# A change to a kernel

A Trainium2 kernel in raw Bass. Each change is traced through the code before it is run; then its result is given, and at the end why.

## The inputs

From the reference program:

~~~python
D_MODEL = 1024
BATCH = 1
SEQ = 512
DEPTH = 1
D_MIX = D_MODEL
D_S5 = D_MIX // 2
S5_GROUP = 16
N_S5_GROUPS = D_S5 // S5_GROUP
S5_STATE = 64
D_GDN = D_MIX - D_S5
GDN_HEAD_DIM = 128
N_GDN_HEADS = D_GDN // GDN_HEAD_DIM
CONV_WIDTH = 4
CHUNK = 64
D_IN = D_S5 + 4 * D_GDN + 2 * N_GDN_HEADS
N_EXPERT_GROUPS = 4
EXPERTS_PER_GROUP = 8
N_EXPERTS = N_EXPERT_GROUPS * EXPERTS_PER_GROUP
TOP_K_IN_GROUP = 2
D_EXPERT = D_MODEL // 4
N_MOD = 6
EPS = 1e-6
DEPTH_2 = 2
N_META = 16
BLOCK = 128
PAD = BLOCK - N_META
D_RNN = D_MODEL
LRU_BLOCKS = 8
LRU_BS = D_RNN // LRU_BLOCKS
LRU_C = 8.0
CONV_A = 4
N_Q_HEADS = 16
N_KV_HEADS = 2
HEAD_DIM = 64
Q_PER_KV = N_Q_HEADS // N_KV_HEADS
WINDOW = 128
Q_DIM = N_Q_HEADS * HEAD_DIM
KV_DIM = N_KV_HEADS * HEAD_DIM
EVEN_IN = 2 * D_RNN + Q_DIM + 2 * KV_DIM
EVEN_MIX = D_RNN + Q_DIM
D_SSM = 2 * D_MODEL
SSD_HEADDIM = 64
SSD_HEADS = D_SSM // SSD_HEADDIM
SSD_GROUPS = 8
SSD_HPG = SSD_HEADS // SSD_GROUPS
SSD_STATE = 128
CONV_C = 4
def setup_inputs(seed=0):
    out = dict(first_inputs(seed))
    for name, value in second_inputs(seed + 1).items():
        if name != "x":
            out[name + "_2"] = value
    return out
def setup_inputs(seed=0):
    import zlib
    import numpy as np
    out = dict(_drawn_inputs(seed))
    spreads = {}
    factors = {'norm1_g': 3.403,
     'lam_re': 64.0,
     'log_step': 101.464,
     's5_b_re': 158.568,
     's5_b_im': 150.832,
     's5_c_re': 167.456,
     's5_c_im': 157.536,
     'w_glu': 2.837,
     'b_glu': 64.0,
     'gdn_norm_g': 3.889,
     'l0_lru_b_a_2': 33.578,
     'l0_lru_b_x_2': 8.0,
     'l0_ffn_conv_b_2': 5.375,
     'l1_ssm_conv_b_2': 7.726,
     'l1_ffn_conv_b_2': 8.0,
     'norm2_g': 6.214,
     'lam_im': 35.304}
    for name, (base, spread) in spreads.items():
        noise = np.random.default_rng([zlib.crc32(name.encode()), seed]).standard_normal(out[name].shape)
        drawn = base * np.exp(spread * noise) if base else spread * noise
        out[name] = jnp.asarray(drawn.astype(out[name].dtype))
    for name, factor in factors.items():
        out[name] = (out[name] * factor).astype(out[name].dtype)
    return out
~~~

## The kernel

This version passes the check below. Parts that the changes do not touch are left out, as marked.

~~~python
from contextlib import ExitStack
import numpy as np
import concourse.bass as bass
from concourse import mybir
F32 = mybir.dt.float32
I32 = mybir.dt.int32
U32 = mybir.dt.uint32
ALU = mybir.AluOpType
ACT = mybir.ActivationFunctionType
AX = mybir.AxisListType.X
P = 128
WORK = 30720
# ... lines 13 to 29 left out
MSTEPS = [0, 0] + 7 * [0, 1, 0] + [1]
MSLOTS = 6
MPAIR, MWHICH, MSLOT, MBEFORE, MLOADS = [], [], [], [], []
for _s, _over in enumerate(MSTEPS):
    _n = MSTEPS[:_s].count(_over)
    MPAIR.append(EXPERTS // 2 + _n if _over else _n)
    for _e in range(2):
# ... lines 37 to 41 left out
        MLOADS.append(sum(1 for _i, _t in enumerate(MSLOT) if _t == _slot and not MSTEPS[_i // 2]))
# ... lines 43 to 54 left out
WSLOTS = 4
# ... lines 56 to 105 left out
def shape_constants():
# ... lines 107 to 125 left out
    put("grp_rank", np.broadcast_to(GROUPS - np.arange(GROUPS, dtype=np.float32), (P, GROUPS)))
    put("exp_rank", np.broadcast_to(EXPERTS - np.arange(EXPERTS, dtype=np.float32), (P, EXPERTS)))
    put("row", i.astype(np.float32))
    put("pick", np.broadcast_to((np.arange(2 * SSD_G - 1) == SSD_G - 1).astype(np.float32), (P, 2 * SSD_G - 1)))
    put("col", np.broadcast_to(np.arange(P, dtype=np.float32), (P, P)))
# ... lines 131 to 135 left out
def program(nc, a):
    with ExitStack() as ctx:
# ... lines 138 to 140 left out
        def sem(name):
            if name not in sems:
                sems[name] = ctx.enter_context(nc.semaphore(name))
            return sems[name]
# ... lines 145 to 155 left out
        ps = ctx.enter_context(nc.psum_tensor("ps", [P, 8, 512], F32))
        def at(off, *shape):
            n = int(np.prod(shape))
            v = work[:, off:off + n]
            if len(shape) == 1:
                return v
            names = " ".join(f"d{i}" for i in range(len(shape)))
            return v.rearrange(f"p ({names}) -> p {names}", **{f"d{i}": s for i, s in enumerate(shape)})
# ... lines 164 to 233 left out
        r32 = [at(R0 + 144 + 128 * n, CHUNKS, EXPERTS) for n in range(6)]
        r4 = [at(R0 + 912 + 16 * n, CHUNKS, GROUPS) for n in range(4)]
        r1 = [rs[:, 64 + 4 * n:64 + 4 * (n + 1)] for n in range(12)]
        e32 = [at(R0 + 1024 + 32 * n, EXPERTS) for n in range(6)]
        slots = at(R0 + 1216, 2 * CHUNKS)
        slot_n = [at(R0 + 1224 + 8 * n, 2 * CHUNKS) for n in range(2)]
        orank = at(R0 + 1240, OVER)
        move_f = at(R0 + 864, 2, len(MSTEPS))
        over_id = rs[:, 0:OVER].bitcast(U32)
        move = rs[:, 16:16 + 2 * len(MSTEPS)].bitcast(U32).rearrange("p (t s) -> p t s", t=2)
        moe = at(12288, CHUNKS, D)
        yk = at(4096, CHUNKS, 2, D)
        rows_in = nc.dram_tensor("rows_in", (SEQ, D), F32).ap()
        rows_out = nc.dram_tensor("rows_out", (2 * SEQ, D), F32).ap()
        wdt = at(29860, DT, SSD_H)
        mix0 = at(0, 2 * LRU, T2)
        q_fm = at(8448, Q_TILES, T2)
        k_fm = at(12672, 2, T2)
        v_fm = at(13728, T2)
        v_tok = at(14256, len(CH2), P)
        g_lru, x_lru, r_lru, i_lru, a_lru, t_lru = [at(14900 + 2 * T2 * n, 2, T2) for n in range(6)]
        w_lru = at(21300, 2, LRU, P)
        lam8 = sb("lam8", 4, LRU)
        prob = at(23360, 3, 2, 2 + META + 2 * P)
        prob_t = at(25008, 2, 2, 3 * P)
        stat = at(26544, 3, 3, 2)
        m_out = at(16900, DT, T2)
        prod = at(0, FF, T2)
        gact = at(21200, T2)
        uact = at(21800, T2)
        pad = [tmp[:, b, 0:T2 + 3] for b in range(2)]
        z2 = at(0, SSD_X, T2)
        xbc = at(8448, SSD_X + 2 * SSD_G, T2)
# ... lines 267 to 279 stand in the diff
        groot = rs[0:SSD_G, :]
        block = ctx.enter_context(nc.Block())
        @block.sync
        def _(sp):
            def load_unit(n, slot, waits=True):
                if waits:
                    name, count = ENDED[n - WSLOTS]
                    sp.wait_ge(sem(name), count)
                sp.dma_start(ring[:, slot, :], a["stream"][n]).then_inc(sem(f"unit_loaded{slot}"), 16)
            def stream_first(stage):
                n0, units = U0[stage], dict((s[0], s[1]) for s in STAGES)[stage]
                for n in range(n0, n0 + min(WSLOTS, units)):
                    load_unit(n, n % WSLOTS, n >= WSLOTS)
            def stream_rest(stage):
                n0, units = U0[stage] + WSLOTS, dict((s[0], s[1]) for s in STAGES)[stage] - WSLOTS
                trips = max(units, 0) // WSLOTS
                if trips > 1 and stage != "in1":
                    per = ENDED[n0][1] - ENDED[n0 - WSLOTS][1]
                    with sp.Fori(0, trips) as i:
                        for j in range(WSLOTS):
                            slot = (n0 + j) % WSLOTS
                            sp.wait_ge(sem("tile_done"), i * per + ENDED[n0 + j - WSLOTS][1])
                            sp.dma_start(ring[:, slot, :], a["stream"][i * WSLOTS + (n0 + j)]
                                         ).then_inc(sem(f"unit_loaded{slot}"), 16)
                else:
                    trips = 0
                for n in range(n0 + trips * WSLOTS, n0 + units):
                    load_unit(n, n % WSLOTS)
            sp.dma_start(par[:, :], a["params"]).then_inc(sem("inputs_loaded"), 16)
            sp.dma_start(con[:, :], a["consts"]).then_inc(sem("inputs_loaded"), 16)
            sp.dma_start(h[:, :, META:T2], a["x_fm"]).then_inc(sem("inputs_loaded"), 16)
            stream_first("mod1")
# ... lines 312 to 345 left out
            for s in range(3, len(MSTEPS)):
                if not MSTEPS[s]:
# ... lines 348 to 351 left out
            sp.wait_ge(sem("dn_done"), len(MSTEPS))
            for n in range(U0["in0"] + 1, U0["in0"] + WSLOTS):
                load_unit(n, n % WSLOTS)
            for p in range(2):
                sp.wait_ge(sem(f"rows_stored{p}"), 16 * (len(MSTEPS) // 2))
# ... lines 357 to 375 left out
        def _(pe):
# ... lines 377 to 392 left out
            def sums(count, k, first, last, ncols, half_cols, ready=None):
                pe.wait_ge(sem("squares_ready"), count)
# ... lines 395 to 403 left out
            def mod_unit(n, t0, tiles, bank):
                unit_wait(n)
                row = t0 // 2
                for kk in range(4):
                    for odd in range(2):
                        for half in range(2):
                            b, quad = 8 * odd + 4 * half + kk, 32 * (2 * odd + half)
                            m = pe.matmul(ps[quad:quad + 32, bank, 0:P], cz[:, 4 * half + kk, 31 - row:63 - row],
# ... lines 412 to 414 left out
            def mod_turned(count, bank):
                pe.wait_ge(sem("mod_copied"), count)
                pe.transpose(ps[:, bank, 256:256 + P], modrow, ident).then_inc(sem("mod_turned"), 1)
# ... lines 418 to 482 left out
            for c in range(CHUNKS):
# ... lines 484 to 486 left out
                bank = 4 + 2 * (c % 2)
                for hd in range(HEADS):
                    o = slice(hd * P, (hd + 1) * P)
                    pe.transpose(ps[:, bank, o], qkv[:, 4 + hd, tok], ident)
                    m = pe.transpose(ps[:, bank + 1, o], qkv[:, 8 + hd, tok], ident)
# ... lines 492 to 494 left out
                for hd in range(HEADS):
                    m = pe.matmul(ps[:, 2, hd * P:(hd + 1) * P], gate[:, 4 * c + hd:4 * c + hd + 1].broadcast_to([P, P]),
# ... lines 497 to 500 left out
                for hd in range(HEADS):
# ... lines 502 to 504 left out
                    m = pe.matmul(ps[:, 3, o], beta[:, 4 * c + hd:4 * c + hd + 1].broadcast_to([P, P]), ident,
# ... lines 506 to 603 left out
            for n in range(2 * CHUNKS):
                m = pe.matmul(ps[:, 7, 0:2 * len(MSTEPS)], slot_row[:, n, :],
# ... lines 606 to 615 left out
            def gate_up(s):
                p = s % 2
                pe.wait_ge(sem("xt_read"), s + 1)
                for n in (2 * s, 2 * s + 1):
                    if MSTEPS[s]:
                        pe.wait_ge(sem(f"over_loaded{n % 2}"), 16 * (MSTEPS[:s].count(1) + 1))
                    else:
                        pe.wait_ge(sem(f"gu_loaded{MSLOT[n]}"), 16 * MLOADS[n])
                if s >= 2:
                    pe.wait_ge(sem("hidden_ready"), s - 1)
                for k in range(DT):
                    for e in range(2):
                        m = pe.matmul(ps[64 * e:64 * e + 64, p, :], xbt[p][:, k, 64 * e:64 * e + 64],
                                      mw[MSLOT[2 * s + e]][:, k * 512:(k + 1) * 512],
                                      start=(k == 0), stop=(k == DT - 1), tile_position=(0, 64 * e))
                m.then_inc(sem("gu_done"), 1)
            def hidden_turned(s):
                pe.wait_ge(sem("hidden_ready"), s + 1)
                if s:
                    pe.wait_ge(sem("ht_read"), s)
                for k in range(2):
                    m = pe.transpose(ps[:, 4, k * P:(k + 1) * P], h_b[:, s % 2, k * P:(k + 1) * P], ident)
                m.then_inc(sem("ht_done"), 1)
            def down(s):
                pe.wait_ge(sem("ht_read"), s + 1)
                if not MSTEPS[s]:
                    for n in (2 * s, 2 * s + 1):
                        pe.wait_ge(sem(f"dn_loaded{MSLOT[n]}"), 16 * MLOADS[n])
                if s:
                    pe.wait_ge(sem("dn_read"), s)
                for half in range(2):
                    for k in range(2):
                        for e in range(2):
                            w0 = 2 * UNIT + k * D + 512 * half
                            m = pe.matmul(ps[64 * e:64 * e + 64, 5 + half, :], ht_b[:, k, 64 * e:64 * e + 64],
                                          mw[MSLOT[2 * s + e]][:, w0:w0 + 512],
                                          start=(k == 0), stop=(k == 1), tile_position=(0, 64 * e))
                m.then_inc(sem("dn_done"), 1)
            rows_turned(0)
# ... lines 655 to 666 stand in the diff
                    pe.wait_ge(sem("moe_added"), k - 1)
                for c in range(CHUNKS):
                    m = pe.transpose(ps[:, k % 2, c * P:(c + 1) * P], moe[:, c, k * P:(k + 1) * P], ident)
                m.then_inc(sem("moe_turned"), 1)
            norm_sums(2, False)
            norm_sums(3, True)
            q0, n0 = Q0["in0"], U0["in0"]
            u2 = [u[:, k, :] for k in range(DT)]
            def in0(t):
                if t % 2 == 0:
                    unit_wait(n0 + t // 2)
                out_tile(q0 + t, n0 + t // 2, 8 * (t % 2), u2, T2, q0 + t + 1, None if t else 3 * DT)
            def lru_gates(i):
                pe.wait_ge(sem("lru_conv"), i + 1)
                if i == 0:
                    pe.wait_ge(sem("lru_loaded"), 32)
                if i:
                    pe.wait_ge(sem("lru_sig"), i)
                for n in range(2):
                    for s in range(2):
                        m = pe.matmul(ps[:, 4 + 2 * n + s, 0:HALF], w_lru[:, n, i, :],
                                      x_lru[:, i % 2, s * HALF:(s + 1) * HALF], start=True, stop=True)
                m.then_inc(sem("lru_gates"), 1)
            for i in range(LRU):
                in0(2 * i)
                in0(2 * i + 1)
                if i:
                    lru_gates(i - 1)
            for t in range(2 * LRU, 2 * LRU + Q_TILES + 3):
                in0(t)
                if t == 2 * LRU:
                    lru_gates(LRU - 1)
# ... lines 699 to 881 left out
            m.then_inc(sem("csum_done"), 1)
            pe.wait_ge(sem("csum_read"), 2)
            pe.wait_ge(sem("ssm_silu"), 2 * SSD_X)
            SSD = [(c, g) for c in range(len(CH2)) for g in range(SSD_G)]
            def ssd_in(n):
                c, g = SSD[n]
                lo, cnt = CH2[c]
                tok = slice(lo, lo + cnt)
                if n >= 2:
                    pe.wait_ge(sem("ssd_decay"), n - 1)
                    pe.wait_ge(sem("ssd_dve"), n - 1)
                b = 2 * (n % 2)
                for e in range(4):
                    pe.transpose(ps[:, b, P * e:P * e + cnt], cs2[0:cnt, c, 4 * g + e:4 * g + e + 1].broadcast_to([cnt, P]),
                                 ident[0:cnt, 0:cnt])
                B, C = xbc[:, SSD_X + g, tok], xbc[:, SSD_X + SSD_G + g, tok]
                pe.matmul(ps[0:cnt, b + 1, 0:cnt], B, C, start=True, stop=True)
                pe.transpose(ps[0:cnt, b + 1, P:2 * P], B, ident)
                for e in range(2):
                    m = pe.transpose(ps[0:cnt, b + 1, (2 + e) * P:(3 + e) * P], xbc[:, 2 * g + e, tok], ident)
                m.then_inc(sem("ssd_in_done"), 1)
            def ssd_out(n):
                c, g = SSD[n]
                lo, cnt = CH2[c]
                pe.wait_ge(sem("ssd_dve"), n + 1)
                pe.wait_ge(sem("ssd_pool"), n + 1)
                if n >= 2:
                    pe.wait_ge(sem("ssd_out_read"), n - 1)
                if c:
                    pe.wait_ge(sem("st2_ready"), n - SSD_G + 1)
                for pair in range(2):
                    for part in range(2 if c else 1):
# ... lines 914 to 925 stand in the diff
                cnt, (bank, col) = CH2[c][1], gsum[c]
                pe.wait_ge(sem("group_squares"), n + 1)
                for e in range(2):
                    m = pe.matmul(ps[0:SSD_G, bank, col:col + cnt], ccol("pick", SSD_G - 1 - g, SSD_G),
                                  gsq[n % 2][:, e, 0:cnt], start=(g == 0 and e == 0), stop=(g == SSD_G - 1 and e == 1))
                m.then_inc(sem("group_sums"), 1)
            ssd_in(0)
            for n in range(len(SSD) + 4):
                if n + 1 < len(SSD):
                    ssd_in(n + 1)
                if 1 <= n <= len(SSD):
                    ssd_out(n - 1)
                if n >= 4:
                    group_sums(n - 4)
            pe.wait_ge(sem("group_inverse"), 1)
            pe.wait_ge(sem("ssd_out_read"), len(SSD))
            for g in range(SSD_G):
                if g >= 2:
                    pe.wait_ge(sem("mix2_ready"), 2 * (g - 1))
                for s in range(2):
                    m = pe.matmul(ps[:, 4 + 2 * (g % 2) + s, 0:HALF], ident[0:SSD_G, g:g + 1].broadcast_to([SSD_G, P]),
                                  groot[:, s * HALF:(s + 1) * HALF], start=True, stop=True)
                m.then_inc(sem("group_spread"), 1)
            out_product("out2", [xbc[:, k, :] for k in range(SSD_X)], ("mix2_ready", SSD_X), 8)
            ffn("up2", "down2", 10, 8 * DT)
        @block.scalar
        def _(act):
            def norm_squares(n, src, ready, count0, ncols):
                for k in range(DT):
                    s, v = ready(k)
                    act.wait_ge(sem(s), v)
                    if SQ0[n] + k >= 2:
# ... lines 958 to 1061 left out
                act.wait_ge(sem("squares_used"), 16 + c - 1)
                act.activation(sq[:, c % 2, 0:SEQ], ps[:, 6, :], ACT.Square).then_inc(sem("squares_ready"), 1)
                act.activation(o_gdn[:, :, c * P:(c + 1) * P], ps[:, 6, :].rearrange("p (h n) -> p h n", h=HEADS),
                               ACT.Copy).then_inc(sem("o_read"), 1)
                if c:
                    out_root(c - 1)
            out_root(CHUNKS - 1)
            norm_squares(1, lambda k: h[:, k, META:T2], lambda k: ("tile_read", Q0["out1"] + k + 3), 0, SEQ)
            norm_root(1, SEQ)
            for c in range(CHUNKS):
                for s in range(2):
                    act.wait_ge(sem("xtok_done"), 2 * c + s + 1)
                    act.activation(xtok[:, c, 512 * s:512 * (s + 1)], ps[:, 2 + s, :], ACT.Copy
                                   ).then_inc(sem("xtok_read"), 1)
                act.wait_ge(sem("xtok_read"), 2 * c + 2)
                act.dma_start(rows_in[P * c:P * (c + 1), :], xtok[:, c, :]).then_inc(sem("xtok_stored"), 16)
            act.wait_ge(sem("choice_arg"), 1)
            act.activation(r4[1], r4[1], ACT.Exp).then_inc(sem("choice_exp"), 1)
            act.wait_ge(sem("choice_arg"), 2)
            act.activation(r1[6], r1[6], ACT.Exp).then_inc(sem("choice_exp"), 1)
            def rows_out_of_psum(s):
                act.wait_ge(sem("xt_done"), s + 1)
                if s >= 2:
                    act.wait_ge(sem("gu_done"), s - 1)
                act.activation(xbt[s % 2].rearrange("p k n -> p (k n)").rearrange("p (s n) -> p s n", s=2), ps[:, 2:4, :],
                               ACT.Copy).then_inc(sem("xt_read"), 1)
            def gate_silu(s):
                act.wait_ge(sem("gu_done"), s + 1)
                if s >= 2:
                    act.wait_ge(sem("hidden_ready"), s - 1)
                act.activation(silu_b[:, s % 2, :], ps[:, s % 2, 0:D_EXPERT], ACT.Silu).then_inc(sem("silu_ready"), 1)
            rows_out_of_psum(0)
# ... lines 1094 to 1103 stand in the diff
            act.activation(lam8[:, 2, :], lam8[:, 2, :], ACT.Ln).then_inc(sem("softplus_ln"), 1)
            norm_squares(2, lambda k: h[:, k, META:T2], lambda k: ("moe_added", k + 1), 0, SEQ)
            norm_root(2, SEQ)
            act.wait_ge(sem("weights_loaded"), WEIGHTS)
            norm_squares(3, lambda k: h[:, k, :], lambda k: ("normed", 2 * DT + k + 1), 0, T2)
            norm_root(3, T2)
            q0 = Q0["in0"]
            def tile_copy(q, out, func=ACT.Copy, scale=1.0):
                act.wait_ge(sem("tile_done"), q + 1)
                act.activation(halves(out), pair2(q), func, scale=scale).then_inc(sem("tile_read"), 1)
            def lru_functions(i):
                b = i % 2
                act.wait_ge(sem("lru_gates"), i + 1)
                if i >= 2:
                    act.wait_ge(sem("lru_out"), i - 1)
                act.activation(halves(r_lru[:, b, :]), ps[:, 4:6, 0:HALF], ACT.Sigmoid, bias=pcol("b_a", i))
                act.activation(halves(i_lru[:, b, :]), ps[:, 6:8, 0:HALF], ACT.Sigmoid, bias=pcol("b_x", i)
                               ).then_inc(sem("lru_sig"), 1)
                act.drain()
                act.activation(a_lru[:, b, :], r_lru[:, b, :], ACT.Exp, scale=lam8[:, 0, i:i + 1])
                act.activation(t_lru[:, b, :], r_lru[:, b, :], ACT.Tanh, scale=lam8[:, 3, i:i + 1]
                               ).then_inc(sem("lru_decay"), 1)
                act.wait_ge(sem("lru_square"), i + 1)
                act.activation(t_lru[:, b, :], t_lru[:, b, :], ACT.Sqrt).then_inc(sem("lru_root"), 1)
            for i in range(LRU):
                if i >= 2:
                    act.wait_ge(sem("lru_out"), i - 1)
                tile_copy(q0 + 2 * i, g_lru[:, i % 2, :], ACT.Gelu_apprx_tanh)
                if i >= 2:
                    act.wait_ge(sem("lru_conv"), i - 1)
                else:
                    act.wait_ge(sem("pads_ready"), 2)
# ... lines 1136 to 1283 left out
            act.activation(tail2, tail2, ACT.Exp)
# ... lines 1285 to 1293 left out
            for n in range(len(SSD) + 3):
                if n < len(SSD):
# ... lines 1296 to 1298 left out
                    if n >= 2:
                        act.wait_ge(sem("ssd_out_done"), n - 1)
                    bank = ps[:, 2 * b, :].rearrange("p (h n) -> p h n", h=4)
                    d = decay2[b][0:cnt, :, 0:cnt]
                    for e in range(4):
                        act.activation(d[:, e, :], bank[0:cnt, e, 0:cnt], ACT.Relu, scale=-1.0,
                                       bias=cs2[0:cnt, c, 4 * g + e:4 * g + e + 1])
                    if c:
                        act.activation(eg2[b][:, :, 0:cnt], bank[:, :, 0:cnt], ACT.Exp).then_inc(sem("ssd_eg"), 1)
# ... lines 1308 to 1312 left out
            for c, (lo, cnt) in enumerate(CH2):
                bank, col = gsum[c]
                m = act.activation(groot[:, lo:lo + cnt], ps[0:SSD_G, bank, col:col + cnt], ACT.Sqrt,
# ... lines 1316 to 1325 left out
        def _(dve):
            def ts(out, x, s1, s2, op0, op1=None):
                return dve.tensor_scalar(out, x, s1, s2, op0, op1) if op1 is not None else dve.tensor_scalar(out, x, s1, None, op0)
            def tt(out, x, y, op):
                return dve.tensor_tensor(out, x, y, op)
# ... lines 1331 to 1414 left out
            wide = lambda x: x.unsqueeze(2).broadcast_to([P, S5_TILES, 32])
# ... lines 1416 to 1442 left out
            for tab, size in ((fine, 32), (coarse, 16)):
# ... lines 1444 to 1446 left out
                while n < size:
                    dve.drain()
                    wc, ws = (S(x).unsqueeze(2).broadcast_to([P, S5_TILES, n]) for x in (15, 16))
# ... lines 1450 to 1472 left out
            for j in range(S5_TILES):
# ... lines 1474 to 1490 left out
                rho = s5s[:, 6, j:j + 1].broadcast_to([P, SEQ])
# ... lines 1492 to 1519 left out
            per_head = lambda x: x.unsqueeze(1).broadcast_to([P, CHUNKS, HEADS])
# ... lines 1521 to 1553 left out
            for c in range(CHUNKS):
                per_tok = lambda x: x[:, 4 * c:4 * c + 4].unsqueeze(2).broadcast_to([P, HEADS, P])
                all_heads = lambda x: x.unsqueeze(1).broadcast_to([P, HEADS, P])
# ... lines 1557 to 1563 left out
                bank = 4 + 2 * (c % 2)
                tt(kb_g[:, c], heads(bank), per_tok(bcs), mul)
                tt(k_tail[:, c], heads(bank), per_tok(etail), mul)
                tt(v_b[:, c], heads(bank + 1), per_tok(beta), mul).then_inc(sem("turned_read"), 1)
# ... lines 1568 to 1579 left out
            unit = ident.unsqueeze(1).broadcast_to([P, HEADS, P])
# ... lines 1581 to 1629 left out
            over = lambda x, n: x.unsqueeze(2).broadcast_to([P, CHUNKS, n])
            const = lambda name, n: ccol(name, 0, n).unsqueeze(1).broadcast_to([P, CHUNKS, n])
# ... lines 1632 to 1646 left out
            eight = lambda x: x.unsqueeze(3).broadcast_to([P, CHUNKS, GROUPS, 8])
# ... lines 1648 to 1683 left out
            tt(ocmp, e32[2].unsqueeze(1).broadcast_to([P, OVER, EXPERTS]),
               ccol("exp_rank", 0, OVER).unsqueeze(2).broadcast_to([P, OVER, EXPERTS]), add)
            dve.drain()
            tt(r32[2], ps[:, 1, 0:128].rearrange("p (c n) -> p c n", c=CHUNKS),
               e32[5].unsqueeze(1).broadcast_to([P, CHUNKS, EXPERTS]), add)
# ... lines 1689 to 1696 left out
            tt(r32[0], r32[0], e32[0].unsqueeze(1).broadcast_to([P, CHUNKS, EXPERTS]), mul)
# ... lines 1698 to 1708 left out
            nst = len(MSTEPS)
            by_slot = lambda x, n: x.unsqueeze(2).broadcast_to([P, 2 * CHUNKS, n])
            steps_at = lambda lo, n: ccol("col", lo, n).unsqueeze(1).broadcast_to([P, 2 * CHUNKS, n])
            ts(slot_n[0], slots, 1.0 / P, None, mul)
            dve.drain()
            tt(slot_ge[:, :, 1:nst], by_slot(slot_n[0], nst - 1), steps_at(1, nst - 1), ALU.is_ge)
            dve.drain()
            dve.tensor_reduce(slot_n[1], slot_ge[:, :, 1:nst], AX, add)
            dve.drain()
            stt(slots, slot_n[1], -float(P), slots, mul, add)
            tt(slot_ge, by_slot(slot_n[1], nst), steps_at(0, nst), ALU.is_equal)
            dve.drain()
            tt(slot_row, by_slot(slots, P), steps_at(0, P), ALU.is_equal)
            tt(slot_is[:, :, 0, :], slot_ge, by_slot(ccol("tok_at", 0, 2 * CHUNKS), nst), mul)
            tt(slot_is[:, :, 1, :], slot_ge, by_slot(ccol("out_at", 0, 2 * CHUNKS), nst), mul)
            dve.drain().then_inc(sem("slots_ready"), 1)
            dve.wait_ge(sem("places_done"), 2)
            ts(move_f, ps[:, 7, 0:2 * nst].rearrange("p (t s) -> p t s", t=2), float(NOWHERE), None, add)
            dve.drain()
            dve.tensor_copy(move, move_f).then_inc(sem("moves_ready"), 1)
            def hidden(s):
                dve.wait_ge(sem("silu_ready"), s + 1)
                if s >= 2:
                    dve.wait_ge(sem("ht_done"), s - 1)
                tt(h_b[:, s % 2, :], silu_b[:, s % 2, :], ps[:, s % 2, D_EXPERT:], mul).then_inc(sem("hidden_ready"), 1)
            def hidden_out_of_psum(s):
                dve.wait_ge(sem("ht_done"), s + 1)
                if s:
                    dve.wait_ge(sem("dn_done"), s)
                dve.tensor_copy(ht_b, ps[:, 4, 0:2 * P].rearrange("p (k n) -> p k n", k=2)).then_inc(sem("ht_read"), 1)
            def rows_ready(s):
                dve.wait_ge(sem("dn_done"), s + 1)
                if s >= 2:
                    dve.wait_ge(sem(f"rows_stored{s % 2}"), 16 * (s // 2))
                dve.tensor_copy(yb[s % 2].rearrange("p (s n) -> p s n", s=2), ps[:, 5:7, :]).then_inc(sem("dn_read"), 1)
# ... lines 1744 to 1752 stand in the diff
            log1p_args(L(3), L(0), L(1)).then_inc(sem("softplus_arg"), 1)
            dve.wait_ge(sem("softplus_exp"), 2)
            ts(L(2), L(1), 1.0, None, add)
            dve.drain()
            stt(L(3), L(2), -1.0, L(1), add, sub)
            dve.drain()
            dve.reciprocal(L(1), L(2))
            dve.drain()
            tt(L(3), L(3), L(1), mul).then_inc(sem("softplus_one"), 1)
            dve.wait_ge(sem("softplus_ln"), 2)
            tt(L(2), L(2), L(3), sub)
            dve.drain()
            tt(L(2), L(2), L(0), add)
            dve.drain()
            ts(L(0), L(2), -8.0, None, mul)
            ts(L(3), L(2), 8.0, None, mul)
            for c in range(CHUNKS):
                dve.wait_ge(sem(f"result_loaded{c // 2}"), 32)
                ts(moe[:, c, :], yk[:, c, 0, :], r1[7][:, c:c + 1], None, mul)
                dve.drain()
                stt(moe[:, c, :], yk[:, c, 1, :], r1[8][:, c:c + 1], moe[:, c, :], mul, add).then_inc(sem("moe_ready"), 1)
            for k in range(DT):
                dve.wait_ge(sem("moe_turned"), k + 1)
                stt(h[:, k, META:T2], ps[:, k % 2, :], mod[:, 5 * DT + k:5 * DT + k + 1], h[:, k, META:T2], mul, add
                    ).then_inc(sem("moe_added"), 1)
            dve.drain()
            norm_apply(2, lambda k: pcol("normf_g", k), lambda k: h[:, k, META:T2], lambda k: h[:, k, META:T2], SEQ)
            norm_apply(3, lambda k: pcol("pre0", k), lambda k: h[:, k, :], lambda k: u[:, k, :], T2)
            for b in range(2):
                dve.memset(tmp[:, b, 0:3], 0.0)
            dve.drain().then_inc(sem("pads_ready"), 1)
            dve.drain().then_inc(sem("ffn_conv"), 2)
# ... lines 1785 to 1895 left out
            chunks = lambda x: x.unsqueeze(1).broadcast_to([P, nc5, SSD_H])
# ... lines 1897 to 1905 left out
            dve.reciprocal(tail2, sc2)
            dve.drain()
            tt(sa2, sa2, tail2, mul).then_inc(sem("softplus_one"), 1)
# ... lines 1909 to 1917 left out
            dve.drain()
            tt(tail2, gt2_, cs2, sub)
            dve.drain()
            ts(tail2, tail2, 0.0, None, lo_).then_inc(sem("tail_arg"), 1)
            SSD = [(c, g) for c in range(nc5) for g in range(SSD_G)]
            def ssd_mask(n):
                c, g = SSD[n]
                cnt, b = CH2[c][1], n % 2
                dve.wait_ge(sem("ssd_decay"), n + 1)
                d = decay2[b][0:cnt, :, 0:cnt]
                tt(d, d, ps[0:cnt, 2 * b + 1, 0:cnt].unsqueeze(1).broadcast_to([cnt, 4, cnt]), mul).then_inc(sem("ssd_dve"), 1)
            def ssd_result(n):
                c, g = SSD[n]
                (lo, cnt), b = CH2[c], n % 2
                dve.wait_ge(sem("ssd_out_done"), n + 1)
                st = st2[:, 4 * g:4 * g + 4, :]
                new = ps[:, 4 + b, 256:512].rearrange("p (h n) -> p h n", h=4)
                for e in range(2):
                    x = xbc[:, 2 * g + e, lo:lo + cnt]
                    m = stt(x, x, pcol("d_skip", 2 * g + e), ps[:, 4 + b, P * e:P * e + cnt], mul, add)
                m.then_inc(sem("ssd_y"), 1)
                if c:
                    for e in range(4):
                        head = 4 * g + e
                        m = stt(st[:, e, :], st[:, e, :], egt2[:, c, head:head + 1], new[:, e, :], mul, add)
                else:
                    m = dve.tensor_copy(st, new)
                m.then_inc(sem("st2_ready"), 1)
                dve.drain().then_inc(sem("ssd_out_read"), 1)
            dve.wait_ge(sem("gate_exps"), 2)
            for n in range(len(SSD) + 2):
                if n < len(SSD):
# ... lines 1950 to 1964 stand in the diff
                    ssd_mask(n - 1)
                if n >= 2:
                    ssd_result(n - 2)
            dve.wait_ge(sem("v_read"), 2)
            dve.reciprocal(groot, groot).then_inc(sem("group_inverse"), 1)
            for g in range(SSD_G):
                dve.wait_ge(sem("group_spread"), g + 1)
                for e in range(2):
                    x = halves(xbc[:, 2 * g + e, :])
                    stt(x, x, pcol("gate_norm", 2 * g + e), ps[:, 4 + 2 * (g % 2):6 + 2 * (g % 2), 0:HALF], mul, mul
                        ).then_inc(sem("mix2_ready"), 1)
            edge(8, m2_out, lambda k: pcol("post2", k), lambda k: pcol("fpre2", k))
            ffn("up2", 10, 2, 1, None)
        @block.gpsimd
        def _(pool):
            pool.wait_ge(sem("s5_angle"), 2)
            for j in range(S5_TILES):
                if j >= 2:
                    pool.wait_ge(sem("table_used"), j - 1)
                C, Sn = (x.rearrange("p (a b) -> p a b", b=32) for x in table[j % 2])
                t1, t2 = (x.rearrange("p (a b) -> p a b", b=32) for x in tabt)
                f = [x[:, j, :].unsqueeze(1).broadcast_to([P, 16, 32]) for x in fine]
                g = [x[:, j, :].unsqueeze(2).broadcast_to([P, 16, 32]) for x in coarse]
                pool.tensor_tensor(t1, g[0], f[0], ALU.mult)
                pool.tensor_tensor(t2, g[1], f[1], ALU.mult)
                pool.drain()
                pool.tensor_tensor(C, t1, t2, ALU.subtract)
                pool.drain()
                pool.tensor_tensor(t1, g[0], f[1], ALU.mult)
                pool.tensor_tensor(t2, g[1], f[0], ALU.mult)
                pool.drain()
                pool.tensor_tensor(Sn, t1, t2, ALU.add).then_inc(sem("table_ready"), 1)
                pool.drain()
            for v in range(LEVELS):
                mask = ccol("levels", v * P, P).unsqueeze(1).broadcast_to([P, HEADS, P])
# ... lines 2000 to 2003 left out
                        pool.wait_ge(sem("inverse_ready"), c + 1)
                    else:
                        pool.wait_ge(sem("ax_done"), CHUNKS * (v - 2) + c + 1)
                    pool.tensor_tensor(a_lev[:, c], amat[:, c], mask, ALU.mult).then_inc(sem("level_ready"), 1)
            def gather_rows(s):
                pool.indirect_dma_start(out=xb[s % 2], out_offset=None, in_=rows_in,
                                        in_offset=bass.IndirectOffsetOnAxis(ap=move[:, 0, MPAIR[s]:MPAIR[s] + 1], axis=0),
                                        bounds_check=SEQ - 1, oob_is_err=False).then_inc(sem(f"rows_loaded{s % 2}"), 16)
            def gather_expert(n):
                o = MWHICH[n]
                pool.indirect_dma_start(out=mw[MSLOT[n]], out_offset=None, in_=a["experts"],
                                        in_offset=bass.IndirectOffsetOnAxis(ap=over_id[:, o:o + 1], axis=0),
                                        bounds_check=EXPERTS * P - 1, oob_is_err=False
                                        ).then_inc(sem(f"over_loaded{n % 2}"), 16)
            def scatter_rows(s):
                pool.indirect_dma_start(out=rows_out, in_=yb[s % 2], in_offset=None,
                                        out_offset=bass.IndirectOffsetOnAxis(ap=move[:, 1, MPAIR[s]:MPAIR[s] + 1], axis=0),
                                        bounds_check=2 * SEQ - 1, oob_is_err=False).then_inc(sem(f"rows_stored{s % 2}"), 16)
            pool.wait_ge(sem("moves_ready"), 1)
            pool.wait_ge(sem("moves_ready"), 2)
            pool.wait_ge(sem("xtok_stored"), 16 * CHUNKS)
            gather_rows(0)
            gather_rows(1)
            for s in range(2):
                pool.wait_ge(sem("xt_done"), s + 1)
                gather_rows(s + 2)
            for s in range(len(MSTEPS)):
                if s + 4 < len(MSTEPS):
                    pool.wait_ge(sem("xt_done"), s + 3)
                    gather_rows(s + 4)
                pool.wait_ge(sem("dn_read"), s + 1)
                scatter_rows(s)
# ... lines 2036 to 2041 stand in the diff
                c, hp = n // Q_TILES, n % Q_TILES
                cnt = CH2[c][1]
                if n == 0:
                    pool.wait_ge(sem("lru_out"), LRU)
                if n >= 3:
                    pool.wait_ge(sem("prob_turned"), n - 2)
                pool.tensor_tensor(prob[0:cnt, n % 3, :, 0], ccol("strict", 0, 1)[0:cnt, :].broadcast_to([cnt, 2]),
                                   pcol("sinks", 2 * hp, 2)[0:cnt, :], ALU.subtract).then_inc(sem("sinks_placed"), 1)
            for n in range(len(CH2) * SSD_G + 2):
                if n < len(CH2) * SSD_G:
                    c, g = n // SSD_G, n % SSD_G
                    (lo, cnt), b = CH2[c], n % 2
# ... lines 2054 to 2060 stand in the diff
                        C = xbc[:, SSD_X + SSD_G + g, lo:lo + cnt]
                        m = pool.tensor_tensor(cdec[b][:, :, 0:cnt], eg2[b][:, :, 0:cnt], C.unsqueeze(1).broadcast_to([P, 4, cnt]),
                                               ALU.mult)
                    m.then_inc(sem("ssd_pool"), 1)
                if n >= 2:
                    (lo, cnt), g = CH2[(n - 2) // SSD_G], (n - 2) % SSD_G
                    pool.wait_ge(sem("ssd_y"), n - 1)
                    x = xbc[:, 2 * g:2 * g + 2, lo:lo + cnt]
                    pool.tensor_tensor(x, x, z2[:, 2 * g:2 * g + 2, lo:lo + cnt], ALU.mult).then_inc(sem("gated"), 1)
def _units(blocks):
    n = len(blocks) // 16
    return blocks.reshape(n, 16, P, P).transpose(0, 2, 1, 3).reshape(n, P, UNIT)
def _blocks(w, order=None):
    k, m = w.shape[0] // P, w.shape[1] // P
    b = w.reshape(k, P, m, P).transpose(2, 0, 1, 3)
    if order is not None:
        b = b[order]
    return b.reshape(-1, P, P)
def _pad(blocks):
    return np.concatenate([blocks, np.zeros(((-len(blocks)) % 16, P, P), np.float32)])
def _down(w):
    b = _blocks(w).reshape(-1, DOWN_K, P, P)
    return np.concatenate([b, np.zeros((len(b), 16 - DOWN_K, P, P), np.float32)], 1).reshape(-1, P, P)
def _stream(a):
    pairs = [t for i in range(FF) for t in (i, FF + i)]
    w0 = a["l0_w_in_2"]
    q0 = 2 * LRU * P
    kv = q0 + Q_TILES * P
    kdup = [w0[:, kv + HEAD * h:kv + HEAD * (h + 1)] for h in (0, 0, 1, 1)]
    w0 = np.concatenate([w0[:, :kv], *kdup, w0[:, kv + P:kv + 2 * P]], 1)
    order0 = [t for i in range(LRU) for t in (i, LRU + i)] + list(range(2 * LRU, 2 * LRU + Q_TILES + 3))
    ada, in1 = _blocks(a["w_ada"][0]), _blocks(np.ascontiguousarray(a["w_in"][0][:, :20 * P]))
# ... lines 2093 to 2106 left out
def _params(a):
    pairs = np.array([t for i in range(FF) for t in (i, FF + i)])
    rows = lambda v: np.broadcast_to(np.asarray(v).reshape(1, -1), (P, np.asarray(v).size))
# ... lines 2110 to 2173 left out
~~~

## The check

Each version is built for the chip and then run in the instruction-level simulator with its race detector on. The run must end, and the outputs must be finite and agree with the reference within bounds. A version can fail by a data race, a semaphore race, a deadlock, NaN or inf, wrong values, a read of memory that it has not written, or a refusal by the build. The simulator fills memory that was never written with NaN and refuses most reads of bytes that still belong to an earlier tile.

## Change 1, to the kernel above

~~~diff
--- before.py
+++ after.py
@@ -267,13 +267,13 @@
         st2 = at(25344, SSD_H, HEAD)
         T0 = 27392
         xdd = at(T0, 2, 4, HEAD)
-        b_tok = at(T0 + 512, 3, P)
+        b_tok = at(T0 + 512, 2, P)
         dt2, da2, cs2, gt2_, tail2, egt2, sa2, sb2, sc2 = [at(T0 + 1024 + 160 * n, len(CH2), SSD_H) for n in range(9)]
         at_u = lambda off, n: uf[:, off:off + n]
         decay2 = [at_u(512 * n, 512).rearrange("p (h n) -> p h n", h=4) for n in range(2)]
         eg2 = [at_u(1024 + 512 * n, 512).rearrange("p (h n) -> p h n", h=4) for n in range(2)]
         cdec = [at_u(2048 + 512 * n, 512).rearrange("p (h n) -> p h n", h=4) for n in range(2)]
-        xdt = [at_u(3072 + 256 * n, 256).rearrange("p (h n) -> p h n", h=4) for n in range(3)]
+        xdt = [at_u(3072 + 256 * n, 256).rearrange("p (h n) -> p h n", h=4) for n in range(2)]
         m2_out = at(16896, DT, T2)
         gsq = [sq[:, n, 0:2 * P].rearrange("p (e n) -> p e n", e=2) for n in range(2)]
         gsum = [(6, 0), (7, 0), (6, META), (7, P), (6, META + P)]
@@ -655,12 +655,12 @@
             gate_up(0)
             rows_turned(1)
             for s in range(len(MSTEPS)):
-                if s + 1 < len(MSTEPS):
-                    gate_up(s + 1)
                 hidden_turned(s)
                 if s + 2 < len(MSTEPS):
                     rows_turned(s + 2)
                 down(s)
+                if s + 1 < len(MSTEPS):
+                    gate_up(s + 1)
             pe.wait_ge(sem("moe_ready"), CHUNKS)
             for k in range(DT):
                 if k >= 2:
@@ -914,12 +914,12 @@
                         for e in (2 * pair, 2 * pair + 1):
                             out = ps[64 * (e % 2):64 * (e % 2) + 64, 4 + n % 2, P * pair:P * pair + cnt]
                             if part == 0:
-                                pe.matmul(out, xdt[n % 3][0:cnt, e, :], decay2[n % 2][0:cnt, e, 0:cnt], start=True, stop=(c == 0),
+                                pe.matmul(out, xdt[n % 2][0:cnt, e, :], decay2[n % 2][0:cnt, e, 0:cnt], start=True, stop=(c == 0),
                                           tile_position=(0, 64 * (e % 2)))
                             else:
                                 pe.matmul(out, st2[:, 4 * g + e, :], cdec[n % 2][:, e, 0:cnt], start=False, stop=True,
                                           tile_position=(0, 64 * (e % 2)))
-                pe.matmul(ps[:, 4 + n % 2, 256:512], b_tok[0:cnt, n % 3, :], xdd[0:cnt, n % 2].rearrange("p h n -> p (h n)"),
+                pe.matmul(ps[:, 4 + n % 2, 256:512], b_tok[0:cnt, n % 2, :], xdd[0:cnt, n % 2].rearrange("p h n -> p (h n)"),
                           start=True, stop=True).then_inc(sem("ssd_out_done"), 1)
             def group_sums(n):
                 c, g = SSD[n]
@@ -1094,10 +1094,10 @@
             gate_silu(0)
             rows_out_of_psum(1)
             for s in range(len(MSTEPS)):
+                if s + 2 < len(MSTEPS):
+                    rows_out_of_psum(s + 2)
                 if s + 1 < len(MSTEPS):
                     gate_silu(s + 1)
-                if s + 2 < len(MSTEPS):
-                    rows_out_of_psum(s + 2)
             act.wait_ge(sem("softplus_arg"), 2)
             act.activation(lam8[:, 1, :], lam8[:, 1, :], ACT.Exp).then_inc(sem("softplus_exp"), 1)
             act.wait_ge(sem("softplus_one"), 2)
@@ -1744,9 +1744,9 @@
             hidden(0)
             for s in range(len(MSTEPS)):
                 hidden_out_of_psum(s)
+                rows_ready(s)
                 if s + 1 < len(MSTEPS):
                     hidden(s + 1)
-                rows_ready(s)
             L = lambda n: lam8[:, n, :]
             ts(L(3), pcol("lam", 0, LRU), -1.0, None, mul)
             dve.drain()
@@ -1950,15 +1950,14 @@
                     c, g = SSD[n]
                     (lo, cnt), b = CH2[c], n % 2
                     dve.wait_ge(sem("ssd_in_done"), n + 1)
-                    if n >= 3:
-                        dve.wait_ge(sem("ssd_out_done"), n - 2)
-                        dve.wait_ge(sem("ssd_pool"), n - 2)
+                    if n >= 2:
+                        dve.wait_ge(sem("ssd_out_done"), n - 1)
                     bank = ps[:, 2 * b + 1, :]
                     tt(bank[0:cnt, 0:cnt], bank[0:cnt, 0:cnt], upto[0:cnt, 0:cnt], mul)
-                    tt(xdt[n % 3][0:cnt], bank[0:cnt, 2 * P:].rearrange("p (h n) -> p h n", h=4),
+                    tt(xdt[b][0:cnt], bank[0:cnt, 2 * P:].rearrange("p (h n) -> p h n", h=4),
                        dt2[0:cnt, c, 4 * g:4 * g + 4].unsqueeze(2).broadcast_to([cnt, 4, HEAD]), mul
                        ).then_inc(sem("ssd_xdt"), 1)
-                    dve.tensor_copy(b_tok[0:cnt, n % 3, :], bank[0:cnt, P:2 * P])
+                    dve.tensor_copy(b_tok[0:cnt, b, :], bank[0:cnt, P:2 * P])
                 if n == 1:
                     dve.drain()
                 if 1 <= n <= len(SSD):
@@ -2036,6 +2035,9 @@
                 if s + 3 < len(MSTEPS) and MSTEPS[s + 3]:
                     assert MBEFORE[2 * s + 6] == s and not MSTEPS[s + 2]
                     pool.wait_ge(sem("dn_done"), s + 1)
+                    if MSTEPS[s + 1]:
+                        pool.wait_ge(sem("over_loaded0"), 16 * MSTEPS[:s + 2].count(1))
+                        pool.wait_ge(sem("over_loaded1"), 16 * MSTEPS[:s + 2].count(1))
                     gather_expert(2 * s + 6)
                     gather_expert(2 * s + 7)
             for n in range(len(CH2) * Q_TILES):
@@ -2054,7 +2056,7 @@
                     if n >= 2:
                         pool.wait_ge(sem("ssd_out_done"), n - 1)
                     pool.wait_ge(sem("ssd_xdt"), n + 1)
-                    m = pool.tensor_tensor(xdd[0:cnt, b], xdt[n % 3][0:cnt], tail2[0:cnt, c, 4 * g:4 * g + 4].unsqueeze(2).broadcast_to(
+                    m = pool.tensor_tensor(xdd[0:cnt, b], xdt[b][0:cnt], tail2[0:cnt, c, 4 * g:4 * g + 4].unsqueeze(2).broadcast_to(
                         [cnt, 4, HEAD]), ALU.mult)
                     if c:
                         pool.wait_ge(sem("ssd_eg"), n - SSD_G + 1)
~~~

### Trace

1. Hunks, in order.
   - `b_tok` and `xdt` go from three buffers to two.
   - PE MoE loop: `gate_up(s + 1)` moves from the head to after `down(s)`.
   - PE `ssd_out`: indices `n % 3` become `n % 2`.
   - ACT MoE loop: `rows_out_of_psum(s + 2)` now precedes `gate_silu(s + 1)`.
   - DVE MoE loop: `rows_ready(s)` now precedes `hidden(s + 1)`.
   - DVE SSD loop: waits on `ssd_out_done` n-2 and `ssd_pool` n-2 (n >= 3) become `ssd_out_done` n-1 (n >= 2); the writes use `b`.
   - Pool: waits on `over_loaded0/1` before `gather_expert` when `MSTEPS[s + 1]`.
   - Pool SSD: reads `xdt[b]`.

2. Space. `xdt` ends at 3072 + 512 of `uf` instead of 3072 + 768. `b_tok` ends at T0 + 768, below T0 + 1024. Both shrink and nothing else moves.

3. `xdt` reuse. The DVE at n writes `xdt[n % 2]`, last written for n-2. Its readers are Pool's `xdd` product and the PE's `ssd_out(n-2)`. The DVE waits `ssd_out_done` >= n-1, which is the completion of `ssd_out(n-2)`. Does dropping the `ssd_pool` wait expose Pool's read? `ssd_out(n-2)` itself runs `pe.wait_ge(sem("ssd_pool"), n + 1)` with its own n, hence n-1 here, so Pool's product for n-2 had completed before those matmuls. At n=2: `ssd_out_done` 1 follows `ssd_pool` 1, Pool's read of `xdt[0]`. Covered transitively.

4. `b_tok[n % 2]` has one reader, the last matmul of `ssd_out`, which carries the `ssd_out_done` increment. The same DVE wait covers it. All four writers and readers now use modulo 2: DVE `xdt[b]`, DVE `b_tok[..., b, :]`, PE, and Pool with `b = n % 2`.

5. Does the tighter DVE wait lock up? At DVE n=2 it needs `ssd_out(0)`, which the PE issues in trip 1 after `ssd_in(2)`.
   - `ssd_in(2)` needs `ssd_decay` 1 and `ssd_dve` 1; the mask of 0 is done in DVE trip 1.
   - `ssd_out(0)` needs `ssd_dve` 1 and `ssd_pool` 1; Pool needs `ssd_xdt` 1 from DVE trip 0.

   Middle, n=10: `ssd_out(8)` needs the mask of 8 (DVE trip 9), `ssd_pool` 9, `ssd_out_read` 7 (result of 6, DVE trip 8) and `st2_ready` 1. Pool's trip 8 needs `ssd_xdt` 9, `ssd_out_done` 7 and `ssd_eg` 1; its trip 7 needed `ssd_y` 6, the result of 5 in DVE trip 7. ACT's decay of 8 needs `ssd_out_done` 7. Last DVE write, n=39: `ssd_out(37)` needs the mask of 37 in trip 38. Every dependency lies in an earlier trip.

6. Same-engine reads in that loop: `ssd_mask(n - 1)` reads the PSUM mask product written one trip earlier, with trip n's three operations between, and `if n == 1: dve.drain()` stays. The removed wait held no drain.

7. MoE order on the PE is now `hidden_turned(s)`, `rows_turned(s+2)`, `down(s)`, `gate_up(s+1)`. First trip, s=0:
   - `hidden_turned(0)` needs `hidden_ready` 1, from `hidden(0)` before the DVE loop, fed by `gate_silu(0)` before the ACT loop.
   - `down(0)` needs `ht_read` 1, from `hidden_out_of_psum(0)`.
   - `gate_up(1)` needs `xt_read` 2, from `rows_out_of_psum(1)`, before ACT's loop.

   Trip s=10: `hidden_turned(10)` needs `hidden(10)`, on the DVE after `rows_ready(9)`, which needs `dn_done` 10; `down(9)` is earlier on the PE. No cycle.

8. ACT at s=10: `rows_out_of_psum(12)` needs `xt_done` 13 and `gu_done` 11. `rows_turned(12)` follows only `hidden_turned(10)`, and `gate_up(10)` is earlier still. `gate_silu(11)` then needs `gu_done` 12, from `gate_up(11)` at the end of PE trip 10, whose `xt_read` 12 is from ACT's previous trip. Last: ACT at s=22 skips rows and runs `gate_silu(23)`; PE trip 22 runs `gate_up(23)`. Closed.

9. Is any PSUM bank or buffer now unprotected?
   - Gate banks: `gate_up(s)` still waits `hidden_ready` s-1 for s >= 2, after which bank `s % 2` has been read by both ACT and DVE.
   - Bank 4 waits `ht_read`; banks 5 and 6 wait `dn_read`.
   - `xbt` is overwritten after `gu_done` s-1, `silu_b` after `hidden_ready` s-1, `ht_b` after `dn_done` s.
   - `rows_turned` writes banks 2 and 3; formerly `gate_up(s+1)` with its `xt_read` s+2 wait stood before `rows_turned(s+2)`. Its own waits are in lines 606 to 615, left out, so whether it waits `xt_read` itself cannot be settled. No printed line shows a fault.

10. Pool's expert gathers. `MSTEPS` has 24 entries with ones at 3, 6, ..., 21 and 23. `gather_expert` runs at s = 0, 3, ..., 18 and 20. Normally the previous over load is for step s, consumed by `gate_up(s)` before `down(s)`, so `dn_done` s+1 proves it landed. At s=20 the previous load is for step 21. The old order put `gate_up(21)` before `down(20)`; the new one does not, so would step 23's increments mix with step 21's? The new wait asks 16 * `MSTEPS[:22].count(1)` = 16 * 7 = 112 on both semaphores, exactly step 21's load (issued at s=18). PE's wait at step 21 is 16 * (6 + 1) = 112, at step 23 it is 128. The increments stay separate.

11. Can that wait hang? Step 21's gathers were issued earlier on Pool with no further condition, so 112 arrives. Slot reuse for step 23: `MBEFORE[46] == 20`, and `dn_done` 21 follows `down(20)`, after `gate_up(20)`. PE's `gate_up(23)` is in trip 22, after Pool's trip 20 could run on `dn_done` 21. No cycle.

12. Stores: `rows_ready(s)` needs `rows_stored` from `scatter_rows(s-2)`, which needs `dn_read` s-1 and Pool's `xt_done` s+1, from `rows_turned(s)` in PE trip s-2, before `down(s-2)`. With `rows_ready` moved earlier, nothing on the DVE between matters to it. The SP loads wait in lines 348 to 351, left out; the printed parts show one load per slot reuse.

13. Weighing. Every printed path closes. The riskiest access is the DVE write of `xdt[n % 2]` without a direct `ssd_pool` wait, closed by `ssd_out`'s `pe.wait_ge(sem("ssd_pool"), n + 1)`; the step-23 gather is closed by the added 112 waits. Residual doubt sits with the unseen waits of `rows_turned`. The forecast is a pass.

Verdict before the run: it passes the check (chance of passing: 83 in 100).

### Result

The version passed the check. It also gave the right result on a Trainium2 chip.

## Why change 1 passed

A near version failed with a semaphore race:

~~~text
SemaphoreRace: PE (I-3282) waits for semaphore $187 over_loaded0 >= 112, which can be met by Pool (I-14408) (incremented it to 112) and also by Pool (I-14427) (incremented it to 128): on hardware the wait may pass after either.
~~~

From that version to this one:

~~~diff
--- before.py
+++ after.py
@@ -2036,4 +2036,7 @@
                     assert MBEFORE[2 * s + 6] == s and not MSTEPS[s + 2]
                     pool.wait_ge(sem("dn_done"), s + 1)
+                    if MSTEPS[s + 1]:
+                        pool.wait_ge(sem("over_loaded0"), 16 * MSTEPS[:s + 2].count(1))
+                        pool.wait_ge(sem("over_loaded1"), 16 * MSTEPS[:s + 2].count(1))
                     gather_expert(2 * s + 6)
                     gather_expert(2 * s + 7)
~~~

The pass hangs most on the shared semaphores `over_loaded0` and `over_loaded1`. `MSTEPS` has ones at 3, 6, ..., 21 and 23, so among the Pool trips where `MSTEPS[s + 3]` holds, only at s = 20 does `MSTEPS[s + 1]` hold too: the load for step 23 is issued while step 21's may still be pending. `gate_up(21)` waits for 16 * (6 + 1) = 112, and step 23's gather raises the count to 128.

In the kernel before the change, `gate_up(21)` stood ahead of `down(20)` on the PE, so Pool's `dn_done` 21 meant that the wait for 112 had already passed. The change puts `gate_up(s + 1)` after `down(s)`, and `dn_done` 21 no longer says that.

The added `pool.wait_ge(sem("over_loaded0"), 16 * MSTEPS[:s + 2].count(1))` asks for 112, and its twin does so for `over_loaded1`, before either new gather. Without these lines the near version failed: the PE wait for 112 could be met by the increment to 112 and also by that to 128. The values identify these as, most likely, `gather_expert(42)` and `gather_expert(46)`, the even-numbered loads of steps 21 and 23.

The deciding rule, from the message, is that a wait must not be satisfiable by a later increment that is ordered neither after the wait nor after the increments that the wait counts. The Trainium skill's page on DMA agrees: two DMAs in flight on one semaphore can fill each other's count. The new wait cannot hang, since step 21's gathers were issued in trip 18.

The trace in hindsight. The forecast was right, and step 10 decided it: only s = 20 takes the new branch, 16 * 7 = 112 matches the PE's wait at step 21, and step 23 waits for 128. Step 11 rightly closes the hang.

Step 6 is false in one trip: "with trip n's three operations between" does not hold at n = 40, where `if n < len(SSD)` skips all three. What lies between is the rest of trip 39: the `xdt` product, the `b_tok` copy, `ssd_mask(38)` and `ssd_result(37)`.

Step 9 left open whether `rows_turned` waits on `xt_read`, and step 12 left SP's loads open, both on left-out lines. The race-free simulator run settles both for the checker; the chip run shows only a right result.

To carry over. When a reordering moves a consumer's semaphore wait behind the instruction whose completion releases the next DMA on that semaphore, check for each trip that the earlier DMA's full count is awaited before the later one is issued.
